# A change to a kernel

A Trainium2 kernel in Tile. Each change is traced through the code before it is run; then its result is given, and at the end why.

## The inputs

From the reference program:

~~~python
D_MODEL = 1024
BATCH = 1
SEQ = 1024
DEPTH = 1
A_GROUPS = 4
A_GROUP_DIM = 128
A_WIDTH = A_GROUPS * A_GROUP_DIM
A_CHUNK = 128
DN_HEADS = 4
DN_HEAD_DIM = 128
DN_WIDTH = DN_HEADS * DN_HEAD_DIM
DN_CONV = 5
DN_CHUNK = 64
MLA_HEADS = 4
MLA_Q_RANK = 384
MLA_KV_RANK = 256
MLA_NOPE = 128
MLA_ROPE = 64
MLA_V = 128
MLA_WIDTH = MLA_HEADS * MLA_V
ROPE_THETA = 10000.0
Q_BLOCK = 128
MAX_POS_OFFSET = 4096
N_BRANCH = 3
BRANCH_WIDTH = 512
D_FF = 2816
FFN_CONV = 3
RMS_EPS = 1e-6
LN_EPS = 1e-5
IN_SIZES = (2 * A_WIDTH, 3 * DN_WIDTH, DN_WIDTH, 2 * DN_HEADS, 2 * DN_HEADS,
            MLA_Q_RANK, MLA_KV_RANK, MLA_ROPE, N_BRANCH * D_MODEL)
N_IN = 2 * A_WIDTH + 3 * DN_WIDTH + DN_WIDTH + 4 * DN_HEADS + MLA_Q_RANK + MLA_KV_RANK + MLA_ROPE + N_BRANCH * D_MODEL
kernel_name = "hybrid_gmlp_deltanet_mla_encoder"
_first_inputs = setup_inputs
_narrow_inputs = setup_inputs
~~~

The reference program's inputs, by name, type and shape:

~~~text
x: float32 [1, 1024, 1024]
c: float32 [1, 1024]
positions: int32 [1, 1024]
w_ada: float32 [1, 1024, 6144]
b_ada: float32 [1, 6144]
norm_w: float32 [1, 4, 1024]
w_in: float32 [1, 1024, 6864]
b_gate: float32 [1, 3, 1024]
a_ln_w: float32 [1, 512]
a_ln_b: float32 [1, 512]
a_w_sp: float32 [1, 4, 128, 128]
a_b_sp: float32 [1, 4, 128]
dn_conv_w: float32 [1, 5, 1536]
dn_a_log: float32 [1, 2, 4]
dn_dt_bias: float32 [1, 2, 4]
dn_o_norm_w: float32 [1, 128]
mla_q_norm_w: float32 [1, 384]
mla_kv_norm_w: float32 [1, 256]
mla_w_uq: float32 [1, 384, 768]
mla_w_ukv: float32 [1, 256, 1024]
w_branch: float32 [1, 3, 512, 1024]
w_o: float32 [1, 1024, 1024]
ffn_w_up: float32 [1, 1024, 5632]
ffn_conv_w: float32 [1, 3, 5632]
ffn_conv_b: float32 [1, 5632]
ffn_w_down: float32 [1, 2816, 1024]
~~~

## The kernel

This version passes the check below. Parts that the changes do not touch are left out, as marked.

~~~python
import math
from contextlib import ExitStack
from itertools import chain
import numpy as np
import concourse.bass as bass
import concourse.tile as tile
from concourse import mybir
from concourse.masks import make_identity
F32 = mybir.dt.float32
F32R = mybir.dt.float32r
F16 = mybir.dt.float16
I32 = mybir.dt.int32
# ... lines 13 to 15 left out
PSUM = bass.MemoryType.PSUM
DRAM = bass.MemoryType.DRAM
P = 128
D = 1024
S = 1024
KT = D // P
NH = 4
DFF = 2816
# ... lines 24 to 26 left out
def prep(inp):
# ... lines 28 to 44 left out
    cols = [g * P for g in range(4)]
# ... lines 46 to 85 left out
class InOrder:
    def __init__(self, tc, eng):
        self.tc, self.eng, self.last = tc, eng, None
    def __getattr__(self, name):
        def call(*args, **kw):
            ins = getattr(self.eng, name)(*args, **kw)
            if self.last is not None:
                info = mybir.DependencyInfo(mybir.DependencyClass.NoSync, mybir.DependencyReason.DATA)
                self.tc.add_manual_dep(ins.ins, self.last, info, reason="order")
# ... lines 95 to 97 left out
class Tensor:
    def __init__(self, nc, tc):
        self.nc, self.tc, self.kept, self.last, self.t = nc, tc, False, None, 0.0
    def queue(self, ins, moving, passes):
        if self.kept and self.last is not None:
            info = mybir.DependencyInfo(mybir.DependencyClass.NoSync, mybir.DependencyReason.DATA)
            self.tc.add_manual_dep(ins.ins, self.last, info, reason="order")
# ... lines 105 to 107 left out
    def matmul(self, out, w, x, **kw):
        self.queue(self.nc.tensor.matmul(out, w, x, **kw), x, 4 if x.dtype == F32 else 1)
    def transpose(self, out, x, ident):
        self.queue(self.nc.tensor.transpose(out, x, ident), ident, 2)
def build(nc, tc, I, out, dbg=None, stop=None):
    V, A, G, SY = nc.vector, nc.scalar, nc.gpsimd, nc.sync
    T = Tensor(nc, tc)
    main = ExitStack()
    def pool(es, name, bufs=1, side="left", space=None):
        kw = dict(name=name, bufs=bufs)
        if space is not None:
            kw["space"] = space
        else:
            kw["side"] = side
        if space != DRAM:
            kw["reuse_waits"] = "tile"
        return es.enter_context(tc.tile_pool(**kw))
# ... lines 125 to 128 left out
    dram = pool(main, "dram", space=DRAM)
    def ctile(name, shape, dt=F32, src=None):
# ... lines 131 to 134 left out
    def r32(t):
        return t.bitcast(F32)
    def split(hi, lo, src, eng=None, keep=False):
        ins = A.copy(hi, src)
        if keep:
            tc.keep_in_program_order(ins)
        (eng or V).tensor_tensor(lo, src, r32(hi), op=ALU.subtract)
    def mm3(ps, wh, wl, xh, xl, start, stop):
        T.matmul(ps, wh, xh, start=start, stop=False)
        T.matmul(ps, wh, xl, start=False, stop=False)
        T.matmul(ps, wl, xh, start=False, stop=stop)
    ident = ctile("ident", [P, P])
# ... lines 147 to 162 left out
    psE = ExitStack()
    ps_mm = pool(psE, "ps_mm0", 8, space=PSUM)
# ... lines 165 to 173 left out
    def w_split(pl, src, shape, tag, bufs=2, rawbufs=2, parts=1, keep=False, raw=None):
        if raw is None:
            raw = pl.tile(shape, F32, tag=tag + "r", name=tag + "r", bufs=rawbufs)
# ... lines 177 to 185 left out
    with ExitStack() as es:
        xp = pool(es, "sx", side="right")
        tp = pool(es, "s0", side="right")
# ... lines 189 to 191 left out
        T.kept = True
# ... lines 193 to 195 left out
        junk = tp.tile([P, D], F32, tag="hf", name="junk", bufs=2)
        xs = []
        for t in range(KT):
            xs.append(xp.tile([P, D], F32, tag="x", name="x", bufs=6))
# ... lines 200 to 212 left out
            pt = ps_mm.tile([P, 512], F32, tag="mm", name="cb")
# ... lines 214 to 229 left out
            pts = [ps_mm.tile([P, 512], F32, tag="mm", name="xT") for _ in range(2)]
# ... lines 231 to 239 left out
        def nl_mm(t, k, ps, w, n):
            tk = slice(t * P, (t + 1) * P)
            wh, wl = [m[:, min(k, m.shape[1] - 1), :] for m in w]
# ... lines 243 to 249 left out
        def nl_tile():
            return ps_mm.tile([P, 512], F32, tag="mm", name="nl")
        nls = [nl_tile() for _ in range(KT)]
        mods = tp.tile([P, 2 * KT], F32, tag="mods", name="mods")
        raws, wn0 = [], []
        def wn_hi(k):
            raws.append(tp.tile([P, 480], F32, tag="wnr", name="wnr", bufs=2))
            SY.dma_start(raws[k], I["w_nl"][k])
            wn0.append([tp.tile([P, 1, 480], F32R, tag=f"wn{m}", name=f"wn{m}", bufs=3) for m in "hl"])
# ... lines 259 to 274 left out
            f = tp.tile([P, S], F32, tag="hf", name="hf", bufs=2)
# ... lines 276 to 285 left out
        T.kept = False
    def proj_t(f, evac):
        for _ in proj_steps(load_t(f), evac):
# ... lines 289 to 291 left out
    def proj_steps(w, evac):
        wh, wl = w
        for hf in range(2):
            ps = ps_mm.tile([P, 512], F32, tag="mm", name="pj")
# ... lines 296 to 313 left out
    def stile(name, shape, src=None):
# ... lines 315 to 323 left out
    lnb, gg = stile("lnb", [P, 8, 8]), stile("gg", [P, 8, 8])
# ... lines 325 to 328 left out
    A.activation(az, az, AF.Exp, scale=-1.0)
    tc.keep_in_program_order(A.activation(al_b, al_b, AF.Exp))
    A.activation(az, az, AF.Ln, bias=one1)
    V.scalar_tensor_tensor(az, zz, 0.0, az, op0=ALU.max, op1=ALU.add)
# ... lines 333 to 335 left out
    pt = ps_mm.tile([P, 512], F32, tag="mm", name="gps")
# ... lines 337 to 341 left out
    V.tensor_tensor(GLb, Gc, lnb, op=ALU.add)
# ... lines 343 to 348 left out
    psE = ExitStack()
    ps_mm = pool(psE, "ps_mm", 2, space=PSUM)
# ... lines 351 to 354 left out
    def ctile2(name, shape, dt=F32, src=None):
# ... lines 356 to 369 left out
    def dtile(tag, shape, dt=F32, bufs=1):
        return dp.tile(shape, dt, tag=tag, name=tag, bufs=bufs)
# ... lines 372 to 374 left out
    def conv_silu(h, which):
        w = dn_conv[:, h, which, :]
        raw = []
# ... lines 378 to 454 left out
            at = dtile("at", [P, 4, P], bufs=4)
# ... lines 456 to 573 left out
        V.tensor_scalar(ssq, ssq, RMS_EPS, None, op0=ALU.add)
# ... lines 575 to 585 left out
        V.tensor_tensor(o2, oss, oss, op=ALU.mult)
        V.tensor_tensor(so, so, o2, op=ALU.mult)
        V.tensor_scalar(so, so, 1.0 / (P * P), RMS_EPS, op0=ALU.mult, op1=ALU.add)
        G.tensor_tensor(so, so, mhalf[:, 0:8], op=ALU.pow)
        V.tensor_tensor(so, so, oss, op=ALU.mult)
        V.tensor_scalar(so, so, float(P) ** -0.5, None, op0=ALU.mult)
        for eng, n in ((V, 0), (G, 4)):
# ... lines 593 to 596 left out
        for hf in range(2):
# ... lines 598 to 610 left out
        def squares(src, n, keep=None):
# ... lines 612 to 631 left out
        for nm in ("Gp", "nGp", "rowL", "negr", "kds"):
# ... lines 633 to 652 left out
        for hf in range(2):
# ... lines 654 to 664 left out
        for hf in range(2):
# ... lines 666 to 678 left out
        for hf in range(2):
# ... lines 680 to 691 left out
    T.kept = True
# ... lines 693 to 699 left out
    for _ in fill:
        pass
    T.kept = False
# ... lines 703 to 713 left out
    gt2w = late.tile([P, D], F32, tag="gt2w", name="gt2w")
# ... lines 715 to 727 left out
    ADAB = 4
# ... lines 729 to 768 left out
    with ExitStack() as es:
        tp = pool(es, "sa", side="right")
# ... lines 771 to 782 left out
        for c in range(2):
            raw = vN[:, :, c * 256 : c * 256 + 256]
# ... lines 785 to 789 left out
        for c in range(2):
            for t in range(KT):
                ps = ps_mm.tile([P, 512], F32, tag="mm", name="av")
                tk = slice(t * P, (t + 1) * P)
                for k in range(KT):
                    wh, wl = wv[2 * c + k // 4]
# ... lines 796 to 826 left out
        for _ in range(8):
            next(zg[0], None)
        for g in range(4):
            u = us[g]
            for m in "hl":
                (oah if m == "h" else oal).append(ab.tile([P, S], F32R, tag=f"oa{m}{g}", name=f"oa{m}{g}"))
            if g % 2 == 0:
                ada_step()
            for hf in range(2):
# ... lines 836 to 841 left out
                sl = slice(hf * 512, hf * 512 + 512)
                V.tensor_tensor(mf, mf, u[:, sl], op=ALU.mult)
                split(oah[g][:, sl], oal[g][:, sl], mf)
                for _ in range(3):
                    if next(zg[0], 0) == 0:
                        next(zg[1], None)
        for z in zg:
            for _ in z:
                pass
    obp = pool(abE, "obp", side="right")
    obh = [obp.tile([P, S], F32R, tag=f"obh{k}", name=f"obh{k}") for k in range(4)]
    obl = [obp.tile([P, S], F32R, tag=f"obl{k}", name=f"obl{k}") for k in range(4)]
    xp = pool(abE, "xc", side="right")
    xc = []
    ssq = xp.tile([P, KT, 2], F32, tag="ssq", name="ssq")
    def c_norm(t, pl, jpl):
        x = pl.tile([P, 640], F32, tag="xc", name="xc", bufs=2)
        SY.dma_start(x, nl_d[t * P : (t + 1) * P, 16:656])
        junk = jpl.tile([P, 512], F32, tag="adaw", name="cj", bufs=ADAB if jpl is adp else 1)
        A.activation(junk[:, 0:384], x[:, 0:384], AF.Square, accum_out=ssq[:, t, 0:1])
        A.activation(junk[:, 0:256], x[:, 384:640], AF.Square, accum_out=ssq[:, t, 1:2])
        V.tensor_scalar(ssq[:, t, 0:1], ssq[:, t, 0:1], 1.0 / 384, RMS_EPS, op0=ALU.mult, op1=ALU.add)
        V.tensor_scalar(ssq[:, t, 1:2], ssq[:, t, 1:2], 1.0 / 256, RMS_EPS, op0=ALU.mult, op1=ALU.add)
        G.tensor_tensor(ssq[:, t, :], ssq[:, t, :], mhalf[:, 0:2], op=ALU.pow)
        V.tensor_scalar(x[:, 0:384], x[:, 0:384], ssq[:, t, 0:1], None, op0=ALU.mult)
        V.tensor_scalar(x[:, 384:640], x[:, 384:640], ssq[:, t, 1:2], None, op0=ALU.mult)
        xc.append(x)
    if True:
        for h in range(NH):
            z = (*zs, u0, zs[0])[h]
            if h >= 2:
# ... lines 873 to 875 left out
                for _ in z_steps(zs[1], h, z):
# ... lines 877 to 879 left out
            split(obh[h], obl[h], z)
            dump("obf", z, lambda x: x[h])
            dump("oaf", r32(oah[h]), lambda x: x[h])
    for _ in ada_it:
        pass
    inE.close()
    psE.close()
    pre = [w_split(wbp, I["w_br"][n, 0], [P, 4, P], "wb") for n in range(2)]
    psE = ExitStack()
    ps_mm = pool(psE, "ps_mm2", 6, space=PSUM)
    ps_dn = pool(psE, "ps_dn2", 2, space=PSUM)
    acc_d = dram.tile([KT, P, S], F32, tag="acc_d", name="acc_d")
    x1_d = dram.tile([S, D], F32, tag="x1_d", name="x1_d")
    peE = ExitStack()
# ... lines 894 to 900 stand in the diff
    clo = [cp.tile([P, S], F32R, tag=f"clo{k}", name=f"clo{k}") for k in range(5)]
    scE = ExitStack()
    tp = pool(scE, "sc")
    cs = tp.tile([P, 2, KT, 32], F32, tag="cs", name="cs")
    cw = tp.tile([P, 5], F32, tag="cw", name="cw")
    def rope(o1, o2, x1, x2, co, si, shape, tag, nb):
        ta = tp.tile(shape, F32, tag=tag + "a", name=tag + "a", bufs=nb)
        tb = tp.tile(shape, F32, tag=tag + "b", name=tag + "b", bufs=nb)
        V.tensor_tensor(o1, x1, co, op=ALU.mult)
        V.tensor_tensor(ta, x2, si, op=ALU.mult)
        V.tensor_tensor(o2, x2, co, op=ALU.mult)
        V.tensor_tensor(tb, x1, si, op=ALU.mult)
        G.tensor_tensor(o1, o1, ta, op=ALU.subtract)
        G.tensor_tensor(o2, o2, tb, op=ALU.add)
    def c_tab():
# ... lines 916 to 931 left out
        V.tensor_scalar(kn, kn, MAGIC, None, op0=ALU.add)
        V.tensor_scalar(kn, kn, MAGIC, None, op0=ALU.subtract)
        rest = 2 * math.pi
        for bits in (5, 10, 20, None):
            cc = rest if bits is None else math.floor(rest * 2**bits) / 2**bits
            rest -= cc
            V.scalar_tensor_tensor(cs, kn, -cc, cs, op0=ALU.mult, op1=ALU.add)
        V.tensor_scalar(cs[:, 0], cs[:, 0], math.pi / 2, None, op0=ALU.add)
        PIF = 3.1415925
        V.tensor_scalar(cs, cs, PIF, -PIF, op0=ALU.min, op1=ALU.max)
        A.activation(cs, cs, AF.Sin)
        cos, sin = cs[:, 0], cs[:, 1]
# ... lines 944 to 953 stand in the diff
            pb = ps_dn.tile([P, 512], F32, tag="dn", name="kpB")
# ... lines 955 to 963 stand in the diff
        cos, sin = cs[:, 0], cs[:, 1]
        for t in (2, 3):
            c_norm(t, tp, tp)
        wh, wl = w_split(tp, I["w_qp"], [P, 3, 256], "wqp", bufs=1, rawbufs=1, keep=True)
        yield LATC[2], None
        todo = []
        def to_head(n2, tk):
            pt = ps_dn.tile([P, 512], F32, tag="dn", name="qpT")
            for h in range(NH):
                T.transpose(pt[:, h * P : (h + 1) * P], r32(n2)[:, h].rearrange("p a c -> p (a c)"), ident)
            A.copy(qp[:, :, tk], pt.rearrange("p (h c) -> p h c", h=NH))
        for half in range(2):
            sl = slice(half * 512, half * 512 + 512)
            for k in range(5):
                pt = ps_dn.tile([P, 512], F32, tag="dn", name="cT")
                for j in range(4):
                    T.transpose(pt[:, j * P : (j + 1) * P], xc[half * 4 + j][:, k * P : (k + 1) * P], ident)
                A.activation(chi[k][:, sl], pt, AF.Copy, scale=cw[:, k : k + 1])
                V.scalar_tensor_tensor(clo[k][:, sl], pt, cw[:, k : k + 1], r32(chi[k])[:, sl], op0=ALU.mult, op1=ALU.subtract)
                yield LATC[4], None
            if half == 0:
                for t in range(4, KT):
                    c_norm(t, tp if t > 5 else xp, tp)
            for t in range(half * 4, half * 4 + 4):
                ps = ps_mm.tile([P, 512], F32, tag="mm", name="qpe")
                tk = slice(t * P, (t + 1) * P)
                for k in range(3):
                    mm3(ps[:, 0:256], chi[k][:, tk], clo[k][:, tk], wh[:, k, :], wl[:, k, :], k == 0, k == 2)
# ... lines 992 to 997 left out
                A.copy(n2[:, :, 0, :], rq)
                V.tensor_tensor(n2[:, :, 1, :], rq, r32(n2)[:, :, 0, :], op=ALU.subtract)
                todo.append((n2, tk))
                yield LATC[5], None
                if len(todo) > 1:
                    to_head(*todo.pop(0))
            yield LATC[3] if half == 0 else LATC[8], None
# ... lines 1005 to 1007 left out
    def load_up(pl, n, k, gb=3, wpl=None, raw=None):
        w = w_split(wpl or wbp, I["w_br"][n, k], [P, 4, P], "wb", raw=raw)
        return w, load_gate(pl, n, k, gb)
    def load_gate(pl, n, k, gb=3):
        g = pl.tile([P, S], F32, tag="g", name="g", bufs=gb)
# ... lines 1013 to 1015 left out
    def up_half(w, ps, xh, xl, hf):
        wh, wl = w
        for kt in range(4):
            for wt, x in ((wh, xh), (wh, xl), (wl, xh)):
                T.matmul(ps, wt[:, kt, :], x[kt][:, hf * 512 : hf * 512 + 512],
                         start=(kt == 0 and wt is wh and x is xh), stop=(kt == 3 and wt is wl))
                yield
    def up_steps(w, g, xh, xl):
        wh, wl = w
        pss = [ps_mm.tile([P, 512], F32, tag="mm", name="up") for _ in range(2)]
        for kt in range(4):
            for wt, x in ((wh, xh), (wh, xl), (wl, xh)):
                for hf in range(2):
                    T.matmul(pss[hf], wt[:, kt, :], x[kt][:, hf * 512 : hf * 512 + 512],
                             start=(kt == 0 and wt is wh and x is xh), stop=(kt == 3 and wt is wl))
# ... lines 1031 to 1033 left out
        for _ in it:
            pass
    def up_end(g, pss):
        for hf in range(2):
# ... lines 1038 to 1044 left out
        held = None
# ... lines 1046 to 1056 left out
    T.kept = True
# ... lines 1058 to 1062 left out
    for _ in fill:
        pass
    T.kept = False
    scE.close()
    suE.close()
    abE.close()
    wbE.close()
    kvE = ExitStack()
    kv = pool(kvE, "kv", side="right")
    def kvtile(nm):
        return kv.tile([P, S], F32R, tag="kv", name=nm, bufs=16)
    qoE = ExitStack()
    qo = pool(qoE, "qo", side="right")
    def qtile(nm):
        return qo.tile([P, S], F32R, tag="qo", name=nm, bufs=10)
    qnT, knT, vv = [], [], []
    with ExitStack() as es:
        tp = pool(es, "sh")
        def projc(src, kts, oh, ol, tag):
            wh, wl = w_split(tp, src, [P, len(kts), P], tag, bufs=1, rawbufs=1)
            for hf in range(2):
                sl = slice(hf * 512, hf * 512 + 512)
                ps = ps_mm.tile([P, 512], F32, tag="mm", name="pc")
                for n, k in enumerate(kts):
                    mm3(ps, wh[:, n, :], wl[:, n, :], chi[k][:, sl], clo[k][:, sl], n == 0, n == len(kts) - 1)
                split(oh[:, sl], ol[:, sl], ps)
        for h in range(NH):
            q2 = (qtile("qnh"), qtile("qnl"))
            projc(I["w_qn"][h], (0, 1, 2), q2[0], q2[1], "wqn")
            qnT.append(q2)
            k2 = (kvtile("knh"), kvtile("knl"))
            projc(I["w_kn"][h], (3, 4), k2[0], k2[1], "wkn")
            knT.append(k2)
            if h % 2 == 0:
                v2 = [[kvtile("vv").rearrange("p (t c) -> p t c", t=4) for _ in range(2)] for _ in range(2)]
                wh, wl = w_split(tp, I["w_v"][h // 2], [P, 2, 256], "wvv", bufs=1, rawbufs=1)
                for t in range(KT):
                    ps = ps_mm.tile([P, 512], F32, tag="mm", name="vv")
                    tk = slice(t * P, (t + 1) * P)
                    for n in range(2):
                        mm3(ps[:, 0:256], chi[3 + n][:, tk], clo[3 + n][:, tk], wh[:, n, :], wl[:, n, :], n == 0, n == 1)
                    split(v2[0][t // 4][:, t % 4, :], v2[1][t // 4][:, t % 4, :], ps[:, 0:256])
                vv.append(v2)
    cE.close()
    psE.close()
    psE = ExitStack()
    ps_s = pool(psE, "ps_s", 2, space=PSUM)
    ps_t = pool(psE, "ps_t", 2, space=PSUM)
    ps_o = pool(psE, "ps_o", 2, space=PSUM)
    och, ocl = [], []
    scale = 192.0 ** -0.5
    mpE = ExitStack()
    wbc = pool(mpE, "wbc", side="right")
    sm = pool(mpE, "sm", side="right")
    first = []
    with ExitStack() as es:
        tp = pool(es, "sat")
        def scores(u, pns):
            h, qb = u // 8, u % 8
            tk = slice(qb * P, (qb + 1) * P)
            ps = ps_s.tile([P, S], F32, tag="s", name="s")
            for hf in range(2):
                sl = slice(hf * 512, hf * 512 + 512)
                o = ps[:, sl]
                T.matmul(o, qnT[h][0][:, tk], knT[h][0][:, sl], start=True, stop=False)
# ... lines 1128 to 1134 stand in the diff
            V.tensor_scalar(mx[:, 0:1], mx[:, 0:1], -scale, None, op0=ALU.mult)
            pn = tp.tile([P, S], F32, tag="pn", name="pn", bufs=4)
            A.activation(pn, ps, AF.Exp, bias=mx[:, 0:1], scale=scale, accum_out=mx[:, 1:2])
            V.reciprocal(mx[:, 1:2], mx[:, 1:2])
            V.tensor_scalar(pn, pn, mx[:, 1:2], None, op0=ALU.mult)
            pns.append(pn)
        def av_steps(u, pth, ptl):
            h, sl = u // 8, slice((u % 8) * P, (u % 8) * P + 256)
            vh, vl = vv[h // 2]
            vs = slice((h % 2) * P, (h % 2) * P + P)
            po = ps_o.tile([P, 512], F32, tag="o", name="po")
            for kt in range(KT):
                mm3(po[:, 0:256], vh[kt // 4][:, kt % 4, vs], vl[kt // 4][:, kt % 4, vs], pth[:, kt, :], ptl[:, kt, :], kt == 0, kt == KT - 1)
                if kt % 3 == 2:
                    yield
            split(och[h][:, sl], ocl[h][:, sl], po[:, 0:256])
        NU = NH * 8
        nxt, av = [], iter(())
        T.kept = True
        for u in range(2):
            drain(scores(u, nxt))
        for u in range(0, NU, 2):
            if u % 8 == 0:
                och.append(qtile("och"))
                ocl.append(qtile("ocl"))
# ... lines 1160 to 1166 left out
            for b in range(2):
                for hf in range(2):
                    next(fill, None)
                    pt = ps_t.tile([P, 512], F32, tag="t", name="pT")
                    for j in range(4):
                        T.transpose(pt[:, j * P : (j + 1) * P], cur[b][:, (hf * 4 + j) * P : (hf * 4 + j + 1) * P], ident)
                    os_ = (slice(None), slice(hf * 4, hf * 4 + 4), slice(b * P, b * P + P))
                    p4 = pt.rearrange("p (j c) -> p j c", j=4)
                    A.copy(pth[os_], p4)
                    V.tensor_tensor(ptl[os_], p4, r32(pth)[os_], op=ALU.subtract)
# ... lines 1177 to 1179 left out
        for k in range(2):
            raw = kv.tile([P, D], F32, tag="wor", name="wbr")[:, 0:512].rearrange("p (k c) -> p k c", k=4)
            w, g = load_up(sm, 2, k, 2, wbc, raw)
            first.append((w, g, ps_s.tile([P, S], F32, tag="s", name="upc")))
        halves = [[up_half(w, ps[:, hf * 512 : hf * 512 + 512], och, ocl, hf) for w, g, ps in first] for hf in range(2)]
        for it in (halves[0][0], av, halves[0][1], *halves[1]):
            drain(it)
        T.kept = False
        first = [(g, [ps[:, 0:512], ps[:, 512:S]]) for w, g, ps in first]
        for g, pss in first:
            up_end(g, pss)
    peE.close()
    psE.close()
    psE = ExitStack()
    ps_mm = pool(psE, "ps_mm3", 6, space=PSUM)
    ps_dn = pool(psE, "ps_dn3", 2, space=PSUM)
    bigE = ExitStack()
    big = pool(bigE, "big")
    def big_tile(nm):
        return big.tile([P, 4, 512], F32R, tag="big", name=nm, bufs=8)
    def btiles(nm):
        ts = [[big_tile(nm) for _ in range(2)] for _ in range(2)]
        return [[ts[m][k // 4][:, k % 4, :] for k in range(KT)] for m in range(2)]
    mg = [btiles("mg"), btiles("mg")]
    wo = [None] * KT
    def load_wo(k):
        wo[k] = [kvtile("wo") for _ in range(2)]
        raw = kv.tile([P, D], F32, tag="wor", name="wor")
        SY.dma_start(raw, I["w_o"][k])
        split(wo[k][0], wo[k][1], raw)
    for k in range(5):
        load_wo(k)
    acE = ExitStack()
    ap = pool(acE, "ac", side="right")
    acs = [qo.tile([P, S], F32, tag="qo", name="ac", bufs=10) for _ in range(2)]
    gs = [first[0][0], first[1][0], ap.tile([P, S], F32, tag="g2", name="g")]
    def load_c(k):
        g = gs[k % 3]
        SY.dma_start(g, gt_d[2 * KT + k])
        w = w_split(wbc, I["w_br"][2, k], [P, 4, P], "wb", raw=ap.tile([P, 4, P], F32, tag="wbr", name="wbr", bufs=2))
# ... lines 1220 to 1223 left out
    ahead = [load_c(2)]
    for k in range(KT):
        ac = acs[k % 2]
        if k < 2:
            g = first[k][0]
        else:
            if k < KT - 1:
                ahead.append(load_c(k + 1))
            w, g = ahead.pop(0)
# ... lines 1233 to 1235 left out
        if k < KT - 1:
            G.tensor_tensor(g, g, ac, op=ALU.add)
        for hf in range(2):
            if k == KT - 1:
                sl = slice(hf * 512, hf * 512 + 512)
                V.tensor_tensor(g[:, sl], g[:, sl], ac[:, sl], op=ALU.add)
            split(mg[hf][0][k], mg[hf][1][k], g[:, hf * 512 : hf * 512 + 512])
        if k + 2 < KT:
            SY.dma_start(ac, acc_d[k + 2])
        dump("mgf", g, lambda x: x[k])
    acE.close()
    mpE.close()
# ... lines 1248 to 1286 stand in the diff
    def h2_tile(t, pts):
        hf_, c_ = t // 4, slice((t % 4) * P, (t % 4) * P + P)
        for n, pt in enumerate(pts):
            for j in range(4):
                k = n * 4 + j
                T.transpose(pt[:, j * P : (j + 1) * P], x1[t][:, k * P : (k + 1) * P], ident)
            for j in range(4):
                k = n * 4 + j
                o, i_ = F[hf_][:, k, c_], pt[:, j * P : (j + 1) * P]
                if n == 0:
                    A.activation(o, i_, AF.Identity, bias=sh2[:, k : k + 1], scale=sm2[:, k : k + 1])
# ... lines 1298 to 1345 stand in the diff
                if t == 4:
                    for nm in ("B11", "B21"):
                        x_op(nm)
                    for u in range(4):
# ... lines 1350 to 1490 stand in the diff
            c["x"] = dw.tile([P, D], F32, tag="xr", name="x1r", bufs=3)
            SY.dma_start(c["x"], x1_d[tk, :])
# ... lines 1493 to 1506 stand in the diff
                A.dma_start(out[tk, sl], xt[:, sl])
        if (gr, t) != (1, 3):
# ... lines 1509 to 1520 stand in the diff
            for ts in ((0, 1), (2, 3)):
                for f in range(3):
# ... lines 1523 to 1529 stand in the diff
                for hf in range(2):
                    down_mm(gr, f, t, hf)
            get(1)
        for t in range(4):
            c = {}
            for hf in range(2):
# ... lines 1536 to 1545 stand in the diff
    main.close()
def kernel(**inputs):
    import concourse.bacc as bacc
    from concourse.bass_utils import run_bass_kernel_spmd
    arrays = prep(inputs)
    nc = bacc.Bacc("TRN2", target_bir_lowering=False, num_devices=1, dynamic_dma_scratch_size=2048)
    aps = {k: nc.dram_tensor(k, a.shape, mybir.dt.from_np(a.dtype), kind="ExternalInput").ap() for k, a in arrays.items()}
    out = nc.dram_tensor("out", (S, D), F32, kind="ExternalOutput").ap()
# ... lines 1554 to 1556 left out
    return r.results[0]["out"].reshape(1, S, D)
~~~

## The check

Each version is built for the chip and then run in the instruction-level simulator with its race detector on. The run must end, and the outputs must be finite and agree with the reference within bounds. A version can fail by a data race, a semaphore race, a deadlock, NaN or inf, wrong values, a read of memory that it has not written, or a refusal by the build. The simulator fills memory that was never written with NaN and refuses most reads of bytes that still belong to an earlier tile. Tile gives a tile its slot at its first write; tiles of one tag take their slots in the order in which the code first writes them, while other ready work may be reordered; a deadlock over slots is found when the kernel is built. The race detector takes semaphore waits and drains, with what follows from them, as order. Queue order serves between TensorE's matmuls and transposes, except in the row-tile case below; on another engine it does not order a compute instruction's write after an earlier compute instruction's read, whatever the distance. It also counts as data races, when nothing orders them, two engines on one PSUM bank and 32-partition quadrant, reads included; two matmuls from different row tiles of one tiling mode into one bank and quadrant; and two Pool instructions in which different Q7 cores both read or both write the same 16 partitions, the cores being counted from each operand's start partition. A wait on an engine's compute instruction covers its earlier compute instructions. Most reads of SBUF or PSUM bytes last written under another tensor's name are refused, padding included.

## Change 1, to the kernel above

~~~diff
--- before.py
+++ after.py
@@ -894,7 +894,7 @@
     pe = pool(peE, "pe")
     qp = pe.tile([P, NH, S], F32R, tag="qp", name="qp")
     kpa = pe.tile([P, S], F32R, tag="kpa", name="kpa")
-    kpb = pe.tile([64, S], F32R, tag="kpb", name="kpb")
+    kpb = pe.tile([P, S], F32R, tag="kpb", name="kpb")
     cE = ExitStack()
     cp = pool(cE, "cp")
     chi = [cp.tile([P, S], F32R, tag=f"chi{k}", name=f"chi{k}") for k in range(5)]
@@ -944,10 +944,11 @@
         rk = tp.tile([P, KT, 64], F32, tag="rk", name="rk")
         rope(rk[:, :, 0:32], rk[:, :, 32:64], kr[:, :, 0:32], kr[:, :, 32:64], cos, sin, [P, KT, 32], "rk", 1)
         kn2 = tp.tile([P, KT, 2, 64], F32R, tag="kn2", name="kn2")
-        kl2 = tp.tile([P, KT, 64], F32R, tag="kl2", name="kl2")
+        kl2 = tp.tile([P, KT, 2, 64], F32R, tag="kl2", name="kl2")
         A.copy(kn2[:, :, 0, :], rk)
         A.copy(kn2[:, :, 1, :], rk)
-        V.tensor_tensor(kl2, rk, r32(kn2)[:, :, 0, :], op=ALU.subtract)
+        for n in range(2):
+            V.tensor_tensor(kl2[:, :, n, :], rk, r32(kn2)[:, :, 0, :], op=ALU.subtract)
         yield LATC[0], None
         for hf in range(2):
             pa = ps_dn.tile([P, 512], F32, tag="dn", name="kpA")
@@ -955,9 +956,9 @@
             for j in range(4):
                 t = hf * 4 + j
                 T.transpose(pa[:, j * P : (j + 1) * P], r32(kn2)[:, t].rearrange("p a c -> p (a c)"), ident)
-                T.transpose(pb[0:64, j * P : (j + 1) * P], r32(kl2)[:, t, :], ident)
+                T.transpose(pb[:, j * P : (j + 1) * P], r32(kl2)[:, t].rearrange("p a c -> p (a c)"), ident)
             A.copy(kpa[:, hf * 512 : hf * 512 + 512], pa)
-            A.copy(kpb[:, hf * 512 : hf * 512 + 512], pb[0:64, :])
+            A.copy(kpb[:, hf * 512 : hf * 512 + 512], pb)
             yield LATC[1], None
         done["CK"] = T.t
     def c_prep():
@@ -1128,7 +1129,7 @@
                 T.matmul(o, qnT[h][0][:, tk], knT[h][1][:, sl], start=False, stop=False)
                 T.matmul(o, qnT[h][1][:, tk], knT[h][0][:, sl], start=False, stop=False)
                 T.matmul(o, qp[:, h, tk], kpa[:, sl], start=False, stop=False)
-                T.matmul(o, qp[0:64, h, tk], kpb[:, sl], start=False, stop=True)
+                T.matmul(o, qp[:, h, tk], kpb[:, sl], start=False, stop=True)
                 yield
             mx = tp.tile([P, 2], F32, tag="mx", name="mx", bufs=4)
             V.tensor_reduce(mx[:, 0:1], ps, axis=AX.X, op=ALU.max)
@@ -1248,39 +1249,42 @@
     qoE.close()
     NF = DFF // P
     g_d = dram.tile([NF, P, S], F32, tag="g_d", name="g_d")
+    NF = DFF // P
+    g_d = dram.tile([NF, P, S], F32, tag="g_d", name="g_d")
     wuE = ExitStack()
     wup = pool(wuE, "wup")
     fE = ExitStack()
+    x1b = pool(fE, "x1b")
     fp = pool(fE, "fp")
     x1E = ExitStack()
     x1p = pool(x1E, "x1p", side="right")
     tp = pool(x1E, "so", side="right")
-    x1 = [None] * KT
+    x1, xts, wo_ps = [None] * KT, [None] * KT, [None] * KT
     F = [fp.tile([P, KT, 512], F32, tag=f"F{hf}", name=f"F{hf}") for hf in range(2)]
-    def wo_tile(t):
-        tk = slice(t * P, (t + 1) * P)
+    def wo_mm(t):
         hf_, c_ = t // 4, slice((t % 4) * P, (t % 4) * P + P)
-        xt = tp.tile([P, D], F32, tag="xt", name="xt", bufs=2)
-        SY.dma_start(xt, I["x"][tk, :])
-        x1[t] = x1p.tile([P, D], F32, tag="x1", name="x1", bufs=2)
-        pss = [ps_mm.tile([P, 512], F32, tag="mm", name="y") for _ in range(2)]
+        xts[t] = tp.tile([P, D], F32, tag="xt", name="xt")
+        SY.dma_start(xts[t], I["x"][t * P : (t + 1) * P, :])
+        wo_ps[t] = [ps_mm.tile([P, 512], F32, tag="mm", name="y") for _ in range(2)]
         for hf in range(2):
             sl = slice(hf * 512, hf * 512 + 512)
             for k in range(KT):
-                mm3(pss[hf], mg[hf_][0][k][:, c_], mg[hf_][1][k][:, c_], wo[k][0][:, sl], wo[k][1][:, sl], k == 0, k == KT - 1)
-        junk = x1[t]
+                mm3(wo_ps[t][hf], mg[hf_][0][k][:, c_], mg[hf_][1][k][:, c_], wo[k][0][:, sl], wo[k][1][:, sl], k == 0, k == KT - 1)
+    def wo_norm(t):
+        xt, pss = xts[t], wo_ps[t]
+        x1[t] = (x1b if t % 2 else x1p).tile([P, D], F32, tag="x1", name="x1")
         s2 = tp.tile([P, 4], F32, tag="s2", name="s2", bufs=4)
-        for hf in range(2):
-            A.activation(junk[:, hf * 512 : hf * 512 + 512], pss[hf], AF.Square, accum_out=s2[:, hf : hf + 1])
+        halves = [slice(hf * 512, hf * 512 + 512) for hf in range(2)]
+        for hf, sl in enumerate(halves):
+            A.activation(x1[t][:, sl], pss[hf], AF.Square, accum_out=s2[:, hf : hf + 1])
         V.tensor_tensor(s2[:, 0:1], s2[:, 0:1], s2[:, 1:2], op=ALU.add)
         V.tensor_scalar(s2[:, 0:1], s2[:, 0:1], 1.0 / D, RMS_EPS, op0=ALU.mult, op1=ALU.add)
         G.tensor_tensor(s2[:, 0:1], s2[:, 0:1], mhalf[:, 0:1], op=ALU.pow)
-        for hf in range(2):
-            sl = slice(hf * 512, hf * 512 + 512)
+        for hf, sl in enumerate(halves):
             V.scalar_tensor_tensor(x1[t][:, sl], pss[hf], s2[:, 0:1], gt1w[:, sl], op0=ALU.mult, op1=ALU.mult)
         V.tensor_tensor(xt, x1[t], xt, op=ALU.add)
-        G.dma_start(x1_d[tk, :], xt)
-        A.activation(junk, xt, AF.Square, accum_out=s2[:, 2:3])
+        G.dma_start(x1_d[t * P : (t + 1) * P, :], xt)
+        A.activation(x1[t], xt, AF.Square, accum_out=s2[:, 2:3])
         V.tensor_scalar(s2[:, 2:3], s2[:, 2:3], 1.0 / D, RMS_EPS, op0=ALU.mult, op1=ALU.add)
         G.tensor_tensor(s2[:, 2:3], s2[:, 2:3], mhalf[:, 0:1], op=ALU.pow)
         V.tensor_scalar(x1[t], xt, s2[:, 2:3], None, op0=ALU.mult)
@@ -1298,48 +1302,82 @@
                 else:
                     V.tensor_scalar(o, i_, sm2[:, k : k + 1], sh2[:, k : k + 1], op0=ALU.mult, op1=ALU.add)
     X = {}
-    def x_op(nm, pl=None, tag=None):
-        X[nm] = [(pl.tile([P, 4, 512], F32R, tag=f"{tag}{m}", name=f"{nm}{m}") if pl else big_tile(f"{nm}{m}")) for m in "hl"]
+    def x_op(nm, pl=None):
+        X[nm] = [(pl.tile([P, 4, 512], F32R, tag=f"{nm}{m}", name=f"{nm}{m}") if pl else big_tile(f"{nm}{m}")) for m in "hl"]
     def x_split(nm, cols, src, eng=None):
         split(X[nm][0][:, :, cols], X[nm][1][:, :, cols], src, eng)
-    raws = {}
+    raws, W = {}, {}
     def up_load(p):
+        if p >= NF:
+            return
         r = []
         for f in (p, NF + p):
-            r.append(wup.tile([P, KT, P], F32, tag="wur", name="wur", bufs=3))
+            r.append(wup.tile([P, KT, P], F32, tag="wur", name="wur", bufs=4))
             SY.dma_start(r[-1], I["w_up"][f])
         raws[p] = r
         o = [wup.tile([P, KT, P], F32R, tag="wu1", name=f"wu1{m}", bufs=4) for m in "hl"]
         split(o[0], o[1], r[0])
-        return {"A11": [x[:, 0:4, :] for x in o], "A12": [x[:, 4:8, :] for x in o]}
-    def up_sums(p, w):
+        W[p] = {"A11": [x[:, 0:4, :] for x in o], "A12": [x[:, 4:8, :] for x in o]}
+    def sums_32(p):
+        if p >= NF:
+            return
+        r1, r2 = raws[p]
+        s32 = wus.tile([P, KT, P], F32, tag="s32", name="s32")
+        p3, p2 = s32[:, 0:4, :], s32[:, 4:8, :]
+        V.tensor_tensor(p3, r1[:, 0:4, :], r2[:, 0:4, :], op=ALU.add)
+        V.tensor_tensor(p2, p3, r2[:, 4:8, :], op=ALU.add)
+        o = [wus.tile([P, KT, P], F32R, tag="wu32", name=f"wu32{m}", bufs=4) for m in "hl"]
+        split(o[0], o[1], s32)
+        W[p]["P3"], W[p]["P2"] = ([x[:, n * 4 : n * 4 + 4, :] for x in o] for n in range(2))
+        if p >= 2:
+            W[p]["p2"] = p2
+    def sums_14(p):
+        if p >= NF:
+            return
         r1, r2 = raws.pop(p)
-        a11, a12, a21, a22 = r1[:, 0:4, :], r1[:, 4:8, :], r2[:, 0:4, :], r2[:, 4:8, :]
-        pl = sp = wus
-        s32 = sp.tile([P, KT, P], F32, tag="s32", name="s32")
-        s14 = sp.tile([P, KT, P], F32, tag="s14", name="s14")
-        p3, p2, p1, p4 = s32[:, 0:4, :], s32[:, 4:8, :], s14[:, 0:4, :], s14[:, 4:8, :]
-        V.tensor_tensor(p3, a11, a21, op=ALU.add)
-        G.tensor_tensor(p1, a21, a22, op=ALU.add)
-        V.tensor_tensor(p2, a11, p1, op=ALU.add)
-        G.tensor_tensor(p4, a12, p2, op=ALU.add)
-        o = {}
-        for nm, src, shape, eng in (("32", s32, [P, KT, P], V), ("14", s14, [P, KT, P], G), ("22", a22, [P, 4, P], V)):
-            o[nm] = [pl.tile(shape, F32R, tag="wu" + nm, name=f"wu{nm}{m}", bufs=4 if nm != "14" else 2) for m in "hl"]
-            split(o[nm][0], o[nm][1], src, eng)
-        w["P3"], w["P2"] = ([x[:, n * 4 : n * 4 + 4, :] for x in o["32"]] for n in range(2))
-        w["P1"], w["P4"] = ([x[:, n * 4 : n * 4 + 4, :] for x in o["14"]] for n in range(2))
-        w["A22"] = o["22"]
-    def prod(ps, w, x, start):
+        s14 = wuq.tile([P, KT, P], F32, tag="s14", name="s14")
+        G.tensor_tensor(s14[:, 0:4, :], r2[:, 0:4, :], r2[:, 4:8, :], op=ALU.add)
+        p2 = W[p].pop("p2", None)
+        if p2 is None:
+            p2 = s14[:, 4:8, :]
+            G.tensor_tensor(p2, r1[:, 0:4, :], s14[:, 0:4, :], op=ALU.add)
+        G.tensor_tensor(s14[:, 4:8, :], r1[:, 4:8, :], p2, op=ALU.add)
+        a22 = [wus.tile([P, 4, P], F32R, tag="wu22", name=f"wu22{m}", bufs=4) for m in "hl"]
+        split(a22[0], a22[1], r2[:, 4:8, :])
+        W[p]["A22"] = a22
+        o = [wuq.tile([P, KT, P], F32R, tag="wu14", name=f"wu14{m}", bufs=4) for m in "hl"]
+        for n, nm in enumerate(("P1", "P4")):
+            sl = slice(n * 4, n * 4 + 4)
+            split(o[0][:, sl, :], o[1][:, sl, :], s14[:, sl, :], G)
+            W[p][nm] = [x[:, sl, :] for x in o]
+    def prod(ps, w, x, start, cols=slice(0, 512)):
         for k in range(4):
-            wh, wl, xh, xl = w[0][:, k, :], w[1][:, k, :], x[0][:, k, :], x[1][:, k, :]
-            T.matmul(ps, wh, xh, start=start and k == 0, stop=False, skip_group_check=True)
-            T.matmul(ps, wh, xl, start=False, stop=False, skip_group_check=True)
-            T.matmul(ps, wl, xh, start=False, stop=k == 3, skip_group_check=True)
+            wh, wl, xh, xl = w[0][:, k, :], w[1][:, k, :], x[0][:, k, cols], x[1][:, k, cols]
+            T.matmul(ps[:, cols], wh, xh, start=start and k == 0, stop=False, skip_group_check=True)
+            T.matmul(ps[:, cols], wh, xl, start=False, stop=False, skip_group_check=True)
+            T.matmul(ps[:, cols], wl, xh, start=False, stop=k == 3, skip_group_check=True)
+    def t_ops(cols):
+        f11, f21, f12, f22 = F[0][:, 0:4, cols], F[0][:, 4:8, cols], F[1][:, 0:4, cols], F[1][:, 4:8, cols]
+        V.tensor_tensor(f11, f11, f12, op=ALU.subtract)
+        V.tensor_tensor(f12, f22, f12, op=ALU.subtract)
+        yield
+        x_split("T3", cols, f12)
+        yield
+        V.scalar_tensor_tensor(f12, f11, -1.0, f22, op0=ALU.mult, op1=ALU.subtract)
+        x_split("T2", cols, f12)
+        yield
+        x_split("T1", cols, f11, G)
+        yield
+        V.scalar_tensor_tensor(f21, f12, -1.0, f21, op0=ALU.mult, op1=ALU.subtract)
+        x_split("T4", cols, f21)
+        yield
+        x_split("B22", cols, f22, G)
+        yield
     T.kept = True
-    W = {}
     for t in range(KT):
-        wo_tile(t)
+        wo_mm(t)
+        if t < KT - 1:
+            wo_norm(t)
         if t > 0:
             h2_tile(t - 1, [ps_dn.tile([P, 512], F32, tag="dn", name="x1T") for _ in range(2)])
             if t <= 4:
@@ -1350,141 +1388,187 @@
                         for n, nm in enumerate(("B11", "B21")):
                             x_split(nm, slice(u * P, u * P + P), F[0][:, n * 4 : n * 4 + 4, u * P : u * P + P], G if n else V)
         if t == 5:
-            W = {p: up_load(p) for p in range(2)}
+            for p in range(2):
+                up_load(p)
+    ta, tb = t_ops(slice(0, 384)), t_ops(slice(384, 512))
+    next(ta)
+    wo_norm(KT - 1)
     psE.close()
     psE = ExitStack()
     ps_u = pool(psE, "ps_u", space=PSUM)
     uA = [ps_u.tile([P, S], F32, tag=f"uA{n}", name="uA") for n in range(2)]
     uB = [ps_u.tile([P, S], F32, tag=f"uB{n}", name="uB") for n in range(2)]
     half = (slice(0, 512), slice(512, S))
-    def first(p):
+    m7s = {}
+    parts = (slice(0, 384), slice(384, 512))
+    def m1(p):
+        if p >= NF:
+            return
         a, b = uA[p % 2][:, half[1]], uA[p % 2][:, half[0]]
         if p < 2:
             T.matmul(b, W[p]["A11"][0][:, 0, :], X["B11"][0][:, 0, :], start=True, stop=True, skip_group_check=True)
         prod(a, W[p]["A11"], X["B11"], True)
         A.copy(b, a)
-    def second(p):
+    def m2(p):
         prod(uA[p % 2][:, half[0]], W[p]["A12"], X["B21"], False)
-    first(0)
-    second(0)
-    first(1)
-    hxE = ExitStack()
-    def t_ops(cols, sums, n):
-        f11, f21, f12, f22 = F[0][:, 0:4, cols], F[0][:, 4:8, cols], F[1][:, 0:4, cols], F[1][:, 4:8, cols]
-        t3, t1, t2, t4 = (sums.tile([P, 4, n], F32, tag=f"t{k}", name=f"t{k}") for k in (3, 1, 2, 4))
-        V.tensor_tensor(t3, f22, f12, op=ALU.subtract)
-        x_split("T3", cols, t3)
-        V.tensor_tensor(t1, f11, f12, op=ALU.subtract)
-        V.scalar_tensor_tensor(t2, t1, -1.0, f22, op0=ALU.mult, op1=ALU.subtract)
-        x_split("T2", cols, t2)
-        x_split("T1", cols, t1, G)
-        V.scalar_tensor_tensor(t4, t2, -1.0, f21, op0=ALU.mult, op1=ALU.subtract)
-        x_split("T4", cols, t4)
-        x_split("B22", cols, f22, G)
-    h2_tile(KT - 1, [uB[0][:, half[0]], uB[0][:, half[1]]])
-    second(1)
+    def m7_part(p, cols):
+        prod(uB[p % 2][:, half[0]], W[p]["P3"], X["T3"], cols.start == 0, cols)
+    def m7_copy(p):
+        m7s[p] = tg.tile([P, 512], F32, tag="m7", name="m7", bufs=2)
+        A.copy(m7s[p], uB[p % 2][:, half[0]])
+    def m7(p):
+        if p < NF:
+            m7_part(p, slice(0, 512))
+            m7_copy(p)
+    def m6_part(p, cols):
+        prod(uA[p % 2][:, half[1]], W[p]["P2"], X["T2"], False, cols)
+    def e_add(p):
+        V.tensor_tensor(uB[p % 2][:, half[0]], uA[p % 2][:, half[1]], m7s[p], op=ALU.add)
+    def m6(p):
+        m6_part(p, slice(0, 512))
+        e_add(p)
+    def m5(p):
+        a, d = uA[p % 2][:, half[1]], uB[p % 2][:, half[1]]
+        prod(a, W[p]["P1"], X["T1"], False)
+        V.tensor_tensor(d, a, m7s.pop(p), op=ALU.add)
+    def m3(p):
+        prod(uB[p % 2][:, half[0]], W[p]["A22"], X["T4"], False)
+    def m4(p):
+        prod(uA[p % 2][:, half[1]], W[p]["P4"], X["B22"], False)
+        del W[p]
+    m1(0)
+    m2(0)
+    m1(1)
+    m2(1)
     x1E.close()
     kvE.close()
+    hxE = ExitStack()
     hx = pool(hxE, "hx", side="right")
-    tsE = ExitStack()
-    sums = pool(tsE, "sums", side="right")
     for nm in ("T3", "T2"):
         x_op(nm)
     for nm in ("T1", "T4", "B22"):
-        x_op(nm, hx, nm)
-    t_ops(slice(0, 384), sums, 384)
-    t_ops(slice(384, 512), sums, P)
-    tsE.close()
+        x_op(nm, hx)
+    wus = pool(hxE, "wus", side="right")
+    next(ta)
+    sums_32(0)
+    next(ta)
+    sums_32(1)
+    next(ta)
+    h2_tile(KT - 1, [uB[1][:, half[0]], uB[1][:, half[1]]])
+    for n in range(3):
+        next(tb)
+    for pt in parts[:1]:
+        for p in range(2):
+            m7_part(p, pt)
+        for p in range(2):
+            m6_part(p, pt)
+    next(tb)
+    next(ta)
+    next(tb)
+    next(ta)
+    next(tb)
     fE.close()
-    epE = ExitStack()
-    ep = pool(epE, "ep")
     ffE = ExitStack()
-    wus = pool(ffE, "wus", side="right")
     tg = pool(ffE, "sg")
     fcw = tg.tile([P, 44, 3], F32, tag="fcw", name="fcw")
     SY.dma_start(fcw, I["f_conv"])
     V.tensor_scalar(fcw[:, NF : 2 * NF, :], fcw[:, NF : 2 * NF, :], -1.0, None, op0=ALU.mult)
     fcb = tg.tile([P, 44], F32, tag="fcb", name="fcb")
     SY.dma_start(fcb, I["f_cb"])
-    m7s = {}
-    def third(p):
-        e = uB[p % 2][:, half[0]]
-        prod(e, W[p]["P3"], X["T3"], True)
-        m7s[p] = tg.tile([P, 512], F32, tag="m7", name="m7", bufs=2)
-        A.copy(m7s[p], e)
-    def fourth(p):
-        a, e = uA[p % 2][:, half[1]], uB[p % 2][:, half[0]]
-        prod(a, W[p]["P2"], X["T2"], False)
-        V.tensor_tensor(e, a, m7s[p], op=ALU.add)
-    def fifth(p):
-        a, d = uA[p % 2][:, half[1]], uB[p % 2][:, half[1]]
-        prod(a, W[p]["P1"], X["T1"], False)
-        V.tensor_tensor(d, a, m7s.pop(p), op=ALU.add)
-    def last_two(p):
-        prod(uB[p % 2][:, half[0]], W[p]["A22"], X["T4"], False)
-        prod(uA[p % 2][:, half[1]], W[p]["P4"], X["B22"], False)
-        del W[p]
+    wuq = pool(ffE, "wuq")
     def conv(f, ps):
         o = tg.tile([P, S], F32, tag="cv", name="cv", bufs=3)
         A.activation(o, ps, AF.Identity, bias=fcb[:, f : f + 1], scale=fcw[:, f, 1:2])
         V.scalar_tensor_tensor(o[:, 1:S], ps[:, 0 : S - 1], fcw[:, f, 0:1], o[:, 1:S], op0=ALU.mult, op1=ALU.add)
         V.scalar_tensor_tensor(o[:, 0 : S - 1], ps[:, 1:S], fcw[:, f, 2:3], o[:, 0 : S - 1], op0=ALU.mult, op1=ALU.add)
         return o
+    cb = {}
+    def second_row(p):
+        cb[p] = conv(NF + p, uB[p % 2])
     def gated(p):
         a = conv(p, uA[p % 2])
         A.activation(a, a, AF.Silu)
-        b = conv(NF + p, uB[p % 2])
-        V.tensor_tensor(a, a, b, op=ALU.mult)
+        V.tensor_tensor(a, a, cb.pop(p), op=ALU.mult)
         A.dma_start(g_d[p], a)
-    def prep(p):
-        if p < NF:
-            if p not in W:
-                W[p] = up_load(p)
-            up_sums(p, W[p])
     for p in range(2):
-        prep(p)
-    third(0)
-    fourth(0)
-    third(1)
-    fifth(0)
-    last_two(0)
+        m7_part(p, parts[1])
+        m7_copy(p)
+    sums_14(0)
+    for p in range(2):
+        m6_part(p, parts[1])
+        e_add(p)
+    m5(0)
+    sums_14(1)
+    m5(1)
+    m3(0)
+    second_row(0)
+    m4(0)
     gated(0)
-    prep(2)
-    fourth(1)
-    fifth(1)
-    last_two(1)
+    up_load(2)
+    sums_32(2)
+    m3(1)
+    second_row(1)
+    m7(2)
+    sums_14(2)
+    m4(1)
     gated(1)
-    prep(3)
+    m1(2)
+    up_load(3)
+    sums_32(3)
     for p in range(2, NF):
-        first(p)
-        third(p)
-        fourth(p)
-        second(p)
-        fifth(p)
-        last_two(p)
+        m6(p)
+        m7(p + 1)
+        m2(p)
+        m5(p)
+        m1(p + 1)
+        m3(p)
+        second_row(p)
+        m4(p)
+        sums_14(p + 1)
         gated(p)
-        prep(p + 2)
+        up_load(p + 2)
+        sums_32(p + 2)
+    steps = {}
+    def down_raw(gr, f, graw):
+        raw = wup.tile([P, D], F32, tag="wur", name="wdr", bufs=4)
+        SY.dma_start(raw, I["w_dn"][f])
+        SY.dma_start(graw, g_d[f][:, gr * 512 : gr * 512 + 512])
+        return raw
+    def early_steps(n):
+        for f in range(n):
+            graw = tg.tile([P, 512], F32, tag="m7", name="gr", bufs=2)
+            raw = down_raw(0, f, graw)
+            w = big_tile("wd")
+            wd = [w[:, m * 2 : m * 2 + 2, :].rearrange("p a c -> p (a c)") for m in range(2)]
+            if f % 2 == 0:
+                g = big_tile("gg")
+            gg_ = [g[:, (f % 2) * 2 + m, :] for m in range(2)]
+            split(gg_[0], gg_[1], graw, G)
+            split(wd[0], wd[1], raw)
+            steps[0, f] = wd, gg_
+    EARLY = 5
+    early_steps(EARLY)
     ffE.close()
     hxE.close()
+    psE.close()
+    psE = ExitStack()
+    ps_y = pool(psE, "ps_y", space=PSUM)
+    banks = [ps_y.tile([P, 512], F32, tag=f"y{n}", name="y") for n in range(8)]
+    ys = [[banks[n], banks[n + 1]] for n in (0, 4, 6, 2)]
     dnE = ExitStack()
     dw = pool(dnE, "dw", side="right")
-    ys = [uA[0], uB[0], uA[1], uB[1]]
-    steps = {}
     def down_step(gr, f):
-        raw = wup.tile([P, D], F32, tag="wur", name="wdr", bufs=3)
-        SY.dma_start(raw, I["w_dn"][f])
         graw = dw.tile([P, 512], F32, tag="gr", name="gr", bufs=4)
-        SY.dma_start(graw, g_d[f][:, gr * 512 : gr * 512 + 512])
-        pl, n = (ep, 1) if (gr, f) == (0, 0) else (dw, 6)
-        wd = [pl.tile([P, D], F32R, tag=f"wd{m}", name=f"wd{m}", bufs=n) for m in "hl"]
-        gg_ = [pl.tile([P, 512], F32R, tag=f"g{m}", name=f"g{m}", bufs=n) for m in "hl"]
+        raw = down_raw(gr, f, graw)
+        wd = [dw.tile([P, D], F32R, tag=f"wd{m}", name=f"wd{m}", bufs=6) for m in "hl"]
+        gg_ = [dw.tile([P, 512], F32R, tag=f"g{m}", name=f"g{m}", bufs=6) for m in "hl"]
         split(gg_[0], gg_[1], graw)
         split(wd[0], wd[1], raw, G if f % 3 == 2 else V)
         steps[gr, f] = wd, gg_
     def down_mm(gr, f, t, hf):
         wd, g = steps[gr, f]
         tk = slice(t * P, (t + 1) * P)
-        mm3(ys[t][:, half[hf]], g[0][:, tk], g[1][:, tk], wd[0][:, half[hf]], wd[1][:, half[hf]], f == 0, f == NF - 1)
+        mm3(ys[t][hf], g[0][:, tk], g[1][:, tk], wd[0][:, half[hf]], wd[1][:, half[hf]], f == 0, f == NF - 1)
     def finish(gr, t, hf, c):
         tk = slice((gr * 4 + t) * P, (gr * 4 + t + 1) * P)
         if hf == 0:
@@ -1493,14 +1577,14 @@
             c["o"] = dw.tile([P, D], F32, tag="yo", name="yo", bufs=3)
             c["s"] = dw.tile([P, 2], F32, tag="s3", name="s3", bufs=4)
         xt, o, s2 = c["x"], c["o"], c["s"]
-        A.activation(o[:, half[hf]], ys[t][:, half[hf]], AF.Square, accum_out=s2[:, hf : hf + 1])
+        A.activation(o[:, half[hf]], ys[t][hf], AF.Square, accum_out=s2[:, hf : hf + 1])
         if hf == 0:
             return
         V.tensor_tensor(s2[:, 0:1], s2[:, 0:1], s2[:, 1:2], op=ALU.add)
         V.tensor_scalar(s2[:, 0:1], s2[:, 0:1], 1.0 / D, RMS_EPS, op0=ALU.mult, op1=ALU.add)
         G.tensor_tensor(s2[:, 0:1], s2[:, 0:1], mhalf[:, 0:1], op=ALU.pow)
-        for sl in half:
-            V.scalar_tensor_tensor(o[:, sl], ys[t][:, sl], s2[:, 0:1], gt2w[:, sl], op0=ALU.mult, op1=ALU.mult)
+        for n, sl in enumerate(half):
+            V.scalar_tensor_tensor(o[:, sl], ys[t][n], s2[:, 0:1], gt2w[:, sl], op0=ALU.mult, op1=ALU.mult)
         for sl in half:
             V.tensor_tensor(xt[:, sl], xt[:, sl], o[:, sl], op=ALU.add)
             if (gr, t) == (1, 3):
@@ -1509,12 +1593,11 @@
             A.dma_start(out[tk, :], xt)
     LAST = NF - 4
     order = [(gr, f) for gr in range(2) for f in range(NF)]
-    ahead = iter(order)
+    ahead = iter(order[EARLY:])
     def get(n):
         for _ in range(n):
             if (o := next(ahead, None)) is not None:
                 down_step(*o)
-    get(5)
     for gr in range(2):
         f0 = 0
         if gr == 0:
@@ -1523,7 +1606,8 @@
                     for t in ts:
                         for hf in range(2):
                             down_mm(gr, f, t, hf)
-            get(3)
+                    if ts[0] == 0:
+                        get(1)
             f0 = 3
         for f in range(f0, LAST):
             for t in range(4):
@@ -1536,10 +1620,10 @@
                 for f in range(LAST, NF):
                     down_mm(gr, f, t, hf)
                 finish(gr, t, hf, c)
-        get(4 if gr == 0 else 0)
+            if gr == 0:
+                get(1)
     T.kept = False
     dnE.close()
-    epE.close()
     wuE.close()
     bigE.close()
     psE.close()
~~~

### Trace

1. Hunks in diff order.
 - 894: `kpb` goes from 64 to 128 partitions.
 - 944, 955: `kl2` becomes [P,KT,2,64]. The transposes into `pb` and the copy to `kpb` become full height.
 - 1128: the last score matmul contracts 128 rows.
 - 1248: duplicate `NF`/`g_d`; new pool `x1b`; `wo_tile` split into `wo_mm` and `wo_norm`; `xt` and `x1` single-buffered.
 - 1298: `wur` bufs 4; sums split into `sums_32` and `sums_14`; `prod` takes columns; `t_ops` is an in-place generator.
 - 1350: product schedule over `uA`/`uB`, pools `wus`, `wuq`, early down steps in `big`, new pool `ps_y` with 8 banks, `ep` removed.
 - 1493 to 1536: `ys` indexing, `get` placement, `epE.close` removed.

2. Who writes the upper half of `kpb`? The `for n in range(2)` loop writes both halves of `kl2`. The rearranged transpose gives `pb` 128 rows, and `A.copy(kpb[...], pb)` writes all of them. `qp` holds hi rows 0-63 and lo rows 64-127. The new matmul therefore adds q_lo·k_lo, a term that belongs to the exact product. `kl2` grows by 2 KiB per partition in pool `sc`; some of that pool's other tiles are left out, so its total cannot be formed. `kpb` costs nothing more, since an allocation reserves its bytes on all partitions.

3. Duplicate `g_d`: the first tile is never written. Every later use names the second, and `NF` is 22 both times. The printed code gives no conflict.

4. `xt` with one slot: `wo_mm(t)` writes it by DMA after `wo_norm(t-1)`, whose last reader is `V.tensor_scalar(x1[t], xt, ...)`. At t=7, `wo_norm(6)` precedes. `x1`: t=0 in `x1p`, t=1 in `x1b`; t=2 reuses `x1p` after `h2_tile(0)`, traced at t=1. x1[7] reuses x1[5]'s slot after `h2_tile(5)`. Is x1[7] alive when `x1E.close()` comes before `h2_tile(7)`? 7 is odd, so it lies in `x1b`, which belongs to `fE`, closed later. `wo_norm(7)` reads its PSUM before `psE.close()`. Closed.

5. `t_ops` algebra in place: f11 becomes f11−f12 (T1), f12 becomes f22−f12 (T3, split at the next step), then −f11−f22 (T2), f21 becomes −T2−f21 (T4), and f22 is unchanged (B22). These equal the old formulas. `ta` first runs before `wo_norm(7)` on columns 0:384, filled in F[1] by t=4,5,6. `tb` starts after `h2_tile(7)` fills 384:512. The B11/B21 splits of F[0] are traced at t=4, before the overwrite. Count of `next`: ta 1+3+2=6, tb 3+3=6, and six yields exist, so every split including B22 is traced before `fE.close()`.

6. Written bits with split columns. `m7_part(p, 0:384)` starts with start=True. The Trainium skill's PSUM page says that this clears the whole bank's bits and sets only the written columns. The second part, 384:512, has start=False on clear bits, so it overwrites, then accumulates. For p=1, the bank earlier held `h2_tile(7)` transposes in `uB[1]`. Does that leave stale sums? The start=True matmul clears those bits first, and no matmul ever adds into `uB[1]` half 1. `e_add` then writes the e bank whose bits are set, so `m3` adds to it as intended. `m6_part` adds to `uA` half 1, whose bits `m1` set. `m2` adds onto the ACT copy; the dummy matmul for p<2 set those bits and no later start touches that bank. `m2(p)` after `m6(p)` is harmless, since the copy was taken in `m1`.

7. Bank reuse in the steady loop, p=2: `m6(2)`, `m7(3)` into `uB[1]` after `second_row(1)`, `m1(3)` into `uA[1]` after `gated(1)`. In the middle, p=10: `m7(11)` follows `second_row(9)`, and `m1(11)` follows `gated(9)`. At p=21, `m7(22)`, `m1(22)`, `sums_14(22)` and `up_load(23)` all return. Cross-engine accesses to one bank lie in one tile, so dependencies are tracked.

8. Slots.
 - `wur` 4: pairs 0 and 1 fill it; pair 2 follows `sums_14(0)`, and pair p+2 follows `sums_14(p)`.
 - `wu1` 4: `up_load(p+2)` follows `m1(p)` and `m2(p)`.
 - `wu32` 4: `sums_32(p+2)` follows `m7(p)` and `m6(p)`.
 - `s32` 1: held through `W[p]["p2"]` until `sums_14(p)`, which precedes `sums_32(p+1)` from p=2 on. For p<2, p2 is recomputed in `s14`, so `s32` is free.
 - `wu14` and `wu22` 4: `sums_14(2)` follows `m4(0)` and `m3(0)`; `sums_14(3)` follows `m4(1)`.
 - `m7` 2: `m7(p+1)` precedes `m5(p)`, two alive.
 - `cv` 3: two alive.
 No kept TensorE instruction waits on a later one.

9. Space in KiB per partition. Wo phase old: big 64, wup 28, F 32, kv 68, x1 and xt 16 = 208. New: 64+32+4+32+68+8 = 208. New T phase: 64+32+4+32 left, hx 48 and wus 4+16+8 right = 208. Up phase old, in bytes: big 65536, wup 28672, ep 12288, tg 16384+736, hx 49152, wus 40960 = 213728. New: 65536+32768+17120+wuq 20480+49152+wus 28672 = 213728. The peak equals the old one exactly. The down phase is 96 left and about 104 right, less than that.

10. Early down steps: f=0..4 take five `wd` tiles and three `gg` tiles, eight `big` slots. The X operands there (B11, B21, T3, T2) have had their last matmul. Views: `w[:, m*2:m*2+2, :]` flattens to 1024, and `g` index (f%2)*2+m stays in 0..3. For f=4 only the first half is written and read. `graw` is DMA-written from `g_d[f]` after `gated(f)`. GpSimd sees only SBUF.

11. Down loop: `get(1)` three times gives indices 5, 6, 7; f=3..17 gives 8..22 if the left-out line still holds one get. In the last t loop, index 23 makes six `wd` tiles alive (18..23). After t=1, index 24 needs the slot of 18, whose readers run to t=3. Is that a cycle? The matmuls for t=2 and 3 need only 18..21 and do not follow index 24's copy in any kept order; `T.kept` binds TensorE alone. `A.copy` and the splits of 24 are simply blocked while ready `finish` work proceeds. Raws 24..26 fit four `wur` and four `gr` slots. There is no cycle, only a delay.

12. `ps_y`: eight one-bank tags, and `ys` pairs (0,1), (4,5), (6,7), (2,3), disjoint. Each bank starts at f==0, and group 1 follows `finish(0,t,...)`. Pool closing order: `ffE`, `hxE`, then `dnE`, `wuE`, `bigE`, consistent on each side.

13. Weighing: no certain fault was found. The riskiest new access is the split-column start in `m7_part`, closed by `cols.start == 0` and the bank-wide clearing. The remaining doubts are the unseen room for 2 KiB in `sc` and the blocked slot of step 11. The forecast is a pass.

Verdict before the run: it passes the check (chance of passing: 82 in 100).

### Result

The version passed the check.

## Why change 1 passed

A near version deadlocked:

~~~text
DeadlockException: Deadlock detected!
Tile wu14h_13378 (needed by I-13380, InstTensorCopy from kernel.py::138) is waiting for a slot of tag 'wu14' of pool 'wuq' (bufs=2); all of that tag's slots are held by wu14h_13325, wu14l_13326.
Tile s14_13477 (needed by I-13478, InstTensorTensor from kernel.py::1339) is waiting for a slot of tag 's14' (without tag= or offset=, a tile's tag is its name) of pool 'wuq' (bufs=1); all of that tag's slots are held by s14_13370.
Tile wu22h_13480 (needed by I-13482, InstTensorCopy from kernel.py::138) is waiting for a slot of tag 'wu22' of pool 'wus' (bufs=4); all of that tag's slots are held by wu22h_13321, wu22h_13374, wu22l_13322, wu22l_13375.
[cut]
~~~

From that version to this one:

~~~diff
--- before.py
+++ after.py
@@ -1346,5 +1346,5 @@
         split(a22[0], a22[1], r2[:, 4:8, :])
         W[p]["A22"] = a22
-        o = [wuq.tile([P, KT, P], F32R, tag="wu14", name=f"wu14{m}", bufs=2) for m in "hl"]
+        o = [wuq.tile([P, KT, P], F32R, tag="wu14", name=f"wu14{m}", bufs=4) for m in "hl"]
         for n, nm in enumerate(("P1", "P4")):
             sl = slice(n * 4, n * 4 + 4)
~~~

The version holds because the `wu14` pairs of panels 0 and 1 can be alive together. `sums_14(0)` fills one hi/lo pair. The code then runs `m5(0)`, `sums_14(1)`, `m5(1)`, `m3(0)`, `second_row(0)`, `m4(0)`. `m5` reads `P1` and `m4` reads `P4`, and both are views of the same `wu14` tiles, so panel 0's pair is released only after `m4(0)`. `T.kept = True` makes `queue` chain TensorE work in code order, so `m4(0)` stands behind `m5(1)`, which needs panel 1's pair.

With `bufs=2` this closes a cycle: pair 1 waits for `m4(0)`, `m4(0)` for `m5(1)`, and `m5(1)` for pair 1. The message names it: `wu14h_13378` waits while `wu14h_13325` and `wu14l_13326` hold both slots. The other lines are likely followers. `s14_13370` still feeds the unfinished splits. The four `wu22` tiles wait for `m3(0)` and `m3(1)`, also behind `m5(1)`.

`bufs=4` breaks the cycle. In the steady loop `sums_14(p + 1)` comes after `m4(p)`, so the opening sequence is the tight place. The slot rule comes from the message, the order from the code. The deadlock was found at build, so no program exists to reach a chip.

The trace in hindsight. The forecast was right. No step's conclusion proved false, but step 11 wrongly calls a printed line left out: `get(1)` after `down_mm(gr, f, t, hf)` stands in the kernel listing, once for each `f`. Step 8 decides the case: it gives `wu14` four slots and says "`sums_14(2)` follows `m4(0)` and `m3(0)`", which the code confirms. It never set `sums_14(1)` against the later `m4(0)`, the pairing that makes four slots necessary, and step 13 ranked `m7_part` as the riskiest access instead. Its reasons therefore cover the slot count but not the cycle.

The recounted sums agree: 213728 bytes before and after in the up phase, eight `big` slots, and six yields against six `next` calls for each generator. The result settles two doubts in this build: the room in `sc` and the delayed slot for index 24. The gets at f=3..17 needed no assumption: the printed `get(1)` gives indices 8 to 22. Step 2 left the `sc` total open.

To carry over. When a schedule interleaves two panels under a kept TensorE order, find the last reader of each panel's tiles and count every tile of that tag first written for matmuls queued ahead of that reader. Check the hand-written opening sequence separately from the steady loop.
